# A change to a kernel

A Trainium2 kernel in raw Bass. Each change is traced through the code before it is run; then its result is given, and at the end why.

## The inputs

From the reference program:

~~~python
D_MODEL = 1024
BATCH = 1
SEQ = 512
DEPTH = 1
DEC_BATCH = 1
DEC_SEQ = 1024
PAST_LEN = 128
H_RET = 8
DK_RET = 64
DV_RET = 64
RET_CHUNK = 128
H_MLA = 4
MLA_Q_RANK = 256
MLA_KV_RANK = 128
MLA_NOPE = 128
MLA_ROPE = 64
MLA_V = 128
Q_BLOCK = 128
ROPE_BASE = 10000.0
D_MIX = H_RET * DV_RET + H_MLA * MLA_V
D_IN = 2 * H_RET * DK_RET + 2 * H_RET * DV_RET + MLA_Q_RANK + MLA_KV_RANK + MLA_ROPE
N_GROUPS = 4
EXPERTS_PER_GROUP = 8
N_EXPERTS = N_GROUPS * EXPERTS_PER_GROUP
TOP_K = 2
D_EXPERT = 512
MOE_BLOCK = 128
EPS = 1e-6
kernel_name = 'hymba_retnet_mla_hmoe_encoder'
_drawn_inputs = setup_inputs
def setup_inputs(seed: int = 0) -> dict:
    key = jax.random.key(seed)
    ks = jax.random.split(key, 20)
    f32 = jnp.float32
    nrm = lambda k, shape, scale: jax.random.normal(k, shape, f32) * scale
    base_decay = -(5.0 + jnp.arange(H_RET, dtype=f32)) * math.log(2.0)
    return {
        'x_prompt': nrm(ks[0], (BATCH, SEQ, D_MODEL), 1.0),
        'x_sample': nrm(ks[1], (DEC_BATCH, DEC_SEQ, D_MODEL), 1.0),
        'g_mix': 1.0 + nrm(ks[2], (DEPTH, D_MODEL), 0.01),
        'w_in': nrm(ks[3], (DEPTH, D_MODEL, D_IN), D_MODEL ** -0.5),
        'ret_log_decay': base_decay[None, None, :] + nrm(ks[4], (DEPTH, 2, H_RET), 0.1),
        'ret_gn_g': 1.0 + nrm(ks[5], (DEPTH, H_RET * DV_RET), 0.01),
        'mla_q_norm_g': 1.0 + nrm(ks[6], (DEPTH, MLA_Q_RANK), 0.01),
        'w_q_up': nrm(ks[7], (DEPTH, MLA_Q_RANK, H_MLA * (MLA_NOPE + MLA_ROPE)), MLA_Q_RANK ** -0.5),
        'mla_kv_norm_g': 1.0 + nrm(ks[8], (DEPTH, MLA_KV_RANK), 0.01),
        'w_kv_up': nrm(ks[9], (DEPTH, MLA_KV_RANK, H_MLA * (MLA_NOPE + MLA_V)), MLA_KV_RANK ** -0.5),
        'w_out': nrm(ks[10], (DEPTH, D_MIX, D_MODEL), D_MIX ** -0.5),
        'g_ffn': 1.0 + nrm(ks[11], (DEPTH, D_MODEL), 0.01),
        'w_router_group': nrm(ks[12], (DEPTH, D_MODEL, N_GROUPS), D_MODEL ** -0.5),
        'w_router_expert': nrm(ks[13], (DEPTH, D_MODEL, N_EXPERTS), D_MODEL ** -0.5),
        'w_exp_gate': nrm(ks[14], (DEPTH, N_EXPERTS, D_MODEL, D_EXPERT), D_MODEL ** -0.5),
        'w_exp_up': nrm(ks[15], (DEPTH, N_EXPERTS, D_MODEL, D_EXPERT), D_MODEL ** -0.5),
        'w_exp_down': nrm(ks[16], (DEPTH, N_EXPERTS, D_EXPERT, D_MODEL), D_EXPERT ** -0.5),
        'g_final': 1.0 + nrm(ks[17], (D_MODEL,), 0.01),
    }
def setup_inputs(seed=0):
    import zlib
    import numpy as np
    out = dict(_drawn_inputs(seed))
    spreads = {}
    factors = {'g_mix': 3.03,
     'ret_gn_g': 5.763,
     'mla_q_norm_g': 8.0,
     'mla_kv_norm_g': 7.256,
     'g_ffn': 3.097,
     'g_final': 5.744}
    for name, (base, spread) in spreads.items():
        noise = np.random.default_rng([zlib.crc32(name.encode()), seed]).standard_normal(out[name].shape)
        drawn = base * np.exp(spread * noise) if base else spread * noise
        out[name] = __import__('jax').numpy.asarray(drawn.astype(out[name].dtype))
    for name, factor in factors.items():
        out[name] = (out[name] * factor).astype(out[name].dtype)
    return out
~~~

## The kernel

This version passes the check below. Parts that the changes do not touch are left out, as marked.

~~~python
from contextlib import ExitStack
import numpy as np
import concourse.bass as bass
from concourse import mybir
F32 = mybir.dt.float32
F32R = mybir.dt.float32r
BF16 = mybir.dt.bfloat16
I32 = mybir.dt.int32
U32 = mybir.dt.uint32
ALU = mybir.AluOpType
ACT = mybir.ActivationFunctionType
AX = mybir.AxisListType
# ... lines 13 to 16 left out
TILES = 12
TOK = TILES * P
HR, DR = 8, 64
# ... lines 20 to 25 left out
M_KT, M_V, M_CT = 0, 512, 1024
M_W = 1536
# ... lines 28 to 30 left out
        self.eng, self.sem, self.per, self.base, self.n = eng, sem, per, 0, 0
# ... lines 32 to 44 left out
    for half in (0, 1):
        body(0, half, False)
    with eng.Fori(1, tiles // 2 - 1) as r:
        for half in (0, 1):
            body(r, half, False)
    for half in (0, 1):
# ... lines 51 to 64 left out
def phase_sem(nc, sems, name):
    sems.append(nc.alloc_semaphore(name))
    return sems[-1]
SPACE_WORDS = 36504
class Space:
    KEYS, WORK, Q_HI, Q_LO, VALUES = 0, 8192, 12288, 17920, 14336
    ST, PARTS, TABS, KV, TURNED_HI, TURNED_LO = 14336, 18944, 19968, 23040, 25088, 29184
    ROPE, IDENT, ABSORB, SMALL = 33280, 34816, 34944, 36480
    def __init__(self, nc, base, shared, acc):
        self.nc, self.base, self.shared, self.acc = nc, base, shared, acc
        self.absorb, self.ident = self.words("absorb", Space.ABSORB, W_VT), self.words("ident", Space.IDENT, P)
        self.rope = self.words("rope", Space.ROPE, TILES * 2 * DR).rearrange("p (t a d) -> p t a d", t=TILES, a=2)
    def words(self, name, first, count, dt=F32):
        return self.nc.alloc_sbuf_tensor_at(name, [P, count], dt, offset=self.base + 4 * first)[:, :]
    def rounded(self, name, first, count):
        return self.words(name, first, count, F32R)
    def bank(self, i, count=1):
        return self.acc[:, 512 * i:512 * (i + count)]
def phase_project(nc, block, sems, space, lat, x_all, x_turned_all, w_in, g_mix, g_q, g_kv, rope, ident_d, log_decay, gn_g, dist_d, index_d, span_d,
                  mid, mixT, w_cat):
    shared, absorb, ident = space.shared, space.absorb, space.ident
    with ExitStack() as ctx:
        def sem(name):
            return phase_sem(nc, sems, "a_" + name)
        words, rounded = space.words, space.rounded
# ... lines 90 to 93 left out
        w_lo = [rounded("a_w_lo2", Space.KEYS + 4096, 4096), rounded("a_w_lo1", Space.KEYS, 4096), shared[:, 3 * KD * 512:4 * KD * 512]]
        w_lo = [half.rearrange("p (k n) -> p k n", k=KD) for half in w_lo]
        x_row, x_turned = words("a_x_row", Space.WORK, D), words("a_x_turned", Space.WORK + D, D)
        xT_hi = rounded("a_xT_hi", Space.WORK + 2 * D, 2 * D).rearrange("p (a n) -> p a n", a=2)
        xT_lo = rounded("a_xT_lo", Space.Q_HI, 2 * D).rearrange("p (a n) -> p a n", a=2)
        st = [absorb[:, t * 512:(t + 1) * 512] for t in range(3)]
        st += [words(f"a_st{t}", Space.ST + t * 512, 512) for t in range(N - 3)]
        st = [state.rearrange("p (h d) -> p h d", h=HR) for state in st]
        part1, part2 = words("a_part1", Space.PARTS, 512), words("a_part2", Space.PARTS + 512, 512)
        tok = words("a_tok", Space.TABS, 1024).rearrange("p (h a d) -> p h a d", h=HR, a=2)
        wqT = words("a_wqT", Space.TABS + 1024, 1024).rearrange("p (h i) -> p h i", h=HR)
        dmat = words("a_dmat", Space.TABS + 2048, 1024).rearrange("p (a b i) -> p a b i", a=2, b=HR // 2)
        kv = words("a_kv", Space.KV, 2048).rearrange("p (a n) -> p a n", a=2)
        qd, qs = (words(("a_qd", "a_qs")[i], Space.TURNED_HI + 1024 * i, 1024).rearrange("p (h i) -> p h i", h=HR) for i in range(2))
        late = [words(f"a_late{i}", Space.TURNED_HI + 2048 + 512 * i, 512) for i in range(4)]
        late += [words(f"a_late{4 + i}", Space.TURNED_LO + 2048 + 512 * i, 512) for i in range(2)]
        c_tok, ct = (words(("a_c_tok", "a_ct")[i], Space.TURNED_LO + 512 * i, 512) for i in range(2))
        gn_row, gq_row = words("a_gn_row", Space.TURNED_LO + 1024, RW), words("a_gq_row", Space.TURNED_LO + 1536, QRANK)
        gkv_row = words("a_gkv_row", Space.TURNED_LO + 1792, KVRANK)
        rope_sb = space.rope
        small = Map(words("a_small", Space.TURNED_LO + 3072, 1024), 0)
# ... lines 115 to 124 left out
        stage = late
        gate = late[0:2]
        sc = words("a_sc", Space.TURNED_HI + 3072, 1024).rearrange("p (a b i) -> p a b i", a=2, b=HR // 2)
# ... lines 128 to 134 left out
        bank = [space.bank(i) for i in range(8)]
# ... lines 136 to 141 left out
        def piece(m):
            g, k = m // KD, m % KD
            c0, w = COLS[g]
            return k, slice(c0, c0 + w), w_hi[:, SLOT[g], k, 0:w], w_lo[SLOT[g]][:, k, 0:w], stage[m % NST][:, 0:w]
# ... lines 146 to 151 left out
        s_pk, s_turn, s_krot, s_kw, s_kt, s_ktev = (sem(n) for n in ("pk", "turn", "krot", "kw", "kt", "ktev"))
# ... lines 153 to 157 left out
        s_ps, s_sc, s_o, s_osq, s_var, s_ort, s_rs, s_nrm = (
            sem(n) for n in ("ps", "sc", "o", "osq", "var", "ort", "rs", "nrm"))
        s_ret, s_rt, s_rtev = sem("ret"), sem("rt"), sem("rtev")
        s_pc, s_csq, s_croot, s_cinv, s_crs, s_kr, s_krr, s_ctok, s_ct, s_ctev = (
            sem(n) for n in ("pc", "csq", "croot", "cinv", "crs", "kr", "krr", "ctok", "ct", "ctev"))
        s_cst = lat.s_cst
# ... lines 164 to 179 left out
        s_rst = lat.s_rst
        @block.sync
        def _(sp):
# ... lines 183 to 196 left out
            def keep_kv(t):
                sp.wait_ge(s_ktev, t + 1)
                sp.wait_ge(s_vc, t + 1)
                sp.dma_start(mid[t][:, 0:1024], kv[:, t % 2, :]).then_inc(s_kvst[t % 2], 16)
            def load_kv(t):
# ... lines 202 to 206 left out
                sp.dma_start(kv[:, t % 2, :], mid[t][:, 0:1024]).then_inc(s_kv[t % 2], 16)
# ... lines 208 to 220 left out
                    load_row(n + 1)
                load_x(n + 2)
                keep_kv(n - 1)
            keep_kv(N - 1)
            load_kv(0)
            load_kv(1)
            for t in range(N):
                if t == 4:
                    sp.wait_ge(s_o, 3)
                    sp.dma_start(absorb, w_cat[:, 0:W_VT]).then_inc(lat.s_absorb, 16)
                if t + 2 < N:
                    load_x(N + t + 2)
                    if t:
                        load_kv(t + 1)
                elif t + 1 < N:
                    load_kv(t + 1)
# ... lines 237 to 243 stand in the diff
        @block.gpsimd
        def _(pool):
            nc.gpsimd.memset(eps[:], EPS).then_inc(s_eps, 1)
            pool.dma_start(rope_sb[:].rearrange("p t a d -> p t (a d)"),
                           rope.rearrange("t p a d -> p t (a d)")).then_inc(s_tabs, 16)
            pool.dma_start(dist, dist_d).then_inc(s_tabs, 16)
            pool.dma_start(spans, span_d).then_inc(s_tabs, 16)
            pool.dma_start(index[:], index_d).then_inc(s_tabs, 16)
            pool.dma_start(rate[:].rearrange("p a h -> p (a h)"),
                           log_decay.rearrange("a h -> (a h)").partition_broadcast(P)).then_inc(s_tabs, 16)
            for a in range(2):
                pool.dma_start(rate2[a * DR:(a + 1) * DR, :], log_decay[a].partition_broadcast(DR)).then_inc(s_tabs, 16)
            pool.dma_start(gq_row[:], g_q.partition_broadcast(P)).then_inc(s_tabs, 16)
            pool.dma_start(gkv_row[:], g_kv.partition_broadcast(P)).then_inc(s_tabs, 16)
            pool.dma_start(gn_row[:], gn_g.partition_broadcast(P)).then_inc(s_tabs, 16)
            w_v = w_in.rearrange("(p k) n -> p k n", k=KD)
# ... lines 260 to 280 left out
            lat.lower_tile(pool, 0)
            keep(N - 2)
            for t in range(1, 4):
                lat.lower_tile(pool, t)
            finish(N - 1)
            lat.lower_tile(pool, 4)
# ... lines 287 to 301 left out
        def _(pe):
# ... lines 303 to 380 left out
            def turn_latent(t):
# ... lines 382 to 385 left out
                ins.then_inc(s_ct, 1)
# ... lines 387 to 437 left out
        def _(act):
# ... lines 439 to 543 left out
            def take_latent(t):
                act.wait_ge(s_ct, t + 1)
                if t:
                    act.wait_ge(s_cst, 16 * t)
                nc.scalar.copy(ct[:], pT[:]).then_inc(s_ctev, 1)
# ... lines 549 to 576 left out
            for t in range(N):
# ... lines 578 to 580 left out
                    for m in range(G * KD, (G + 1) * KD):
                        split_w(m)
                if t >= 2:
                    take_turned(t - 2)
                latent_norm(t)
                take_queries(t, 0)
                if t:
                    square_out(t - 1)
                if t + 1 < N:
                    hi_of_x(N + t + 1)
                if t:
                    root_out(t - 1)
                take_queries(t, 1)
                if t == N - 1:
                    lat.upper_absorb(act)
                take_gate(t)
                take_latent(t)
# ... lines 598 to 604 stand in the diff
        def _(dve):
            def lo_of_x(n):
                dve.wait_ge(s_hi, n + 1)
                nc.vector.tensor_tensor(xT_lo[:, n % 2, :], x_turned, xT_hi[:, n % 2, :].bitcast(F32),
                                        ALU.subtract).then_inc(s_lo, 1)
            def split_w(m):
                k, _, hi, lo, raw = piece(m)
                dve.wait_ge(s_whi, m + 1)
                nc.vector.scalar_tensor_tensor(out=lo, in0=raw, scalar=g_col[:, k:k + 1], in1=hi.bitcast(F32),
                                               op0=ALU.mult, op1=ALU.subtract).then_inc(s_wlo, 1)
            def invert(t):
                one = slice(t, t + 1)
                dve.wait_ge(s_root, t + 1)
                nc.vector.reciprocal(rstd[:, one], root[:, one]).then_inc(s_rstd, 1)
            def center(t):
                v3 = kv[:, t % 2, 512:1024].rearrange("p (h d) -> p h d", h=HR)
                dve.wait_ge(s_vev, t + 1)
# ... lines 622 to 627 left out
            def rotate(n, src):
                t = n % N
                cos, sin = (rope_sb[:, t, a, :].unsqueeze(1).broadcast_to([P, HR, DR]) for a in range(2))
                x3, a3, b3 = (y.rearrange("p (h d) -> p h d", h=HR) for y in (src, part1[:], part2[:]))
                one = rstd[:, t:t + 1]
                dve.wait_ge(s_tabs, 160)
                dve.wait_ge(s_rstd, t + 1)
                nc.vector.scalar_tensor_tensor(out=a3, in0=x3, scalar=one, in1=cos, op0=ALU.mult, op1=ALU.mult)
                nc.vector.scalar_tensor_tensor(out=b3[:, :, 0:HW], in0=x3[:, :, HW:DR], scalar=one,
                                               in1=sin[:, :, 0:HW], op0=ALU.mult, op1=ALU.mult)
                nc.vector.scalar_tensor_tensor(out=b3[:, :, HW:DR], in0=x3[:, :, 0:HW], scalar=one,
                                               in1=sin[:, :, HW:DR], op0=ALU.mult, op1=ALU.mult).then_inc(s_turn, 1)
                dve.wait_ge(s_turn, n + 1)
                if n < N:
                    return nc.vector.tensor_tensor(k_tok, part1[:], part2[:], ALU.add)
                a4, b4 = (y.unsqueeze(2).broadcast_to([P, HR, 2, DR]) for y in (a3, b3))
                return nc.vector.tensor_tensor(tok[:], a4, b4, ALU.add)
            def turn_keys(t):
# ... lines 646 to 651 left out
                rotate(t, pK[t % 2][:]).then_inc(s_krot, 1)
# ... lines 653 to 695 left out
            def turn_queries(t):
# ... lines 697 to 704 left out
                rotate(N + t, pQ[:]).then_inc(s_qrot, 1)
# ... lines 706 to 722 left out
            def latent(t):
                dve.wait_ge(s_croot, t + 1)
                if t:
                    dve.wait_ge(s_ctok, t)
                    dve.wait_ge(s_ct, t)
# ... lines 728 to 821 left out
            lat.lower_absorb(dve)
            decayed(N - 1, 1)
            lat.lower_rest(dve)
            spread(N - 1)
            normalise(N - 1)
        return turn_last, take_last, bank_of_turned, bank_of_outputs
OUT_HI = ((15, 18), (16, 19), (11, 3), (0, 1), (2, 4), (14, 17), (26, 27), (10, 30))
OUT_LO = ((21, 24), (22, 25), (13, 8), (5, 6), (7, 9), (20, 23), (29, 28), (12, 31))
def out_piece(shared, table, k, c):
    first = table[k][c] * 512
    return shared[:, first:first + 512]
SCALE = float(NOPE + ROPE) ** -0.5
class Latent:
    def __init__(self, nc, space, mid, w_cat, sem):
        self.nc, self.mid, self.w_cat = nc, mid, w_cat
        shared, words, rounded = space.shared, space.words, space.rounded
        self.absorb, self.w_raw = space.absorb, words("c_w_raw", Space.WORK, W_CAT - W_VT)
        self.w_hi, self.w_lo = shared[:, 0:W_CAT], shared[:, W_CAT:2 * W_CAT]
# ... lines 840 to 857 stand in the diff
    def upper_rest(self, act):
        act.wait_ge(self.s_w, 16)
        self.nc.scalar.copy(self.w_hi[:, W_VT:W_QR], self.w_raw[:, 0:512])
        self.nc.scalar.activation(self.w_hi[:, W_QR:W_CAT], self.w_raw[:, 512:1024], ACT.Copy,
                                  scale=SCALE).then_inc(self.s_whi, 1)
    def lower_absorb(self, dve):
        dve.wait_ge(self.s_whi, 1)
        self.nc.vector.tensor_tensor(self.w_lo[:, 0:W_VT], self.absorb, self.w_hi[:, 0:W_VT].bitcast(F32),
                                     ALU.subtract).then_inc(self.s_wlo, 1)
    def lower_rest(self, dve):
        self.nc.vector.memset(self.key_lo[DR:P, 1, :].bitcast(F32), 0.0).then_inc(self.s_zero, 1)
        dve.wait_ge(self.s_whi, 2)
        self.nc.vector.tensor_tensor(self.w_lo[:, W_VT:W_QR], self.w_raw[:, 0:512],
                                     self.w_hi[:, W_VT:W_QR].bitcast(F32), ALU.subtract)
        self.nc.vector.scalar_tensor_tensor(out=self.w_lo[:, W_QR:W_CAT], in0=self.w_raw[:, 512:1024], scalar=SCALE,
# ... lines 873 to 887 stand in the diff
                                     ALU.subtract)
        self.nc.gpsimd.tensor_tensor(self.key_lo[0:DR, 1, cols], x3[0:DR, 3, :],
                                     self.key_hi[0:DR, 1, cols].bitcast(F32), ALU.subtract).then_inc(self.s_clo, 1)
def phase_latent(nc, block, sems, space, lat, w_out, mixT, turn_last, take_last, bank_of_turned, bank_of_outputs):
    with ExitStack() as ctx:
        def sem(name):
            return phase_sem(nc, sems, "c_" + name)
        shared, words, rounded = space.shared, space.words, space.rounded
        ident = space.ident
        angles = space.rope
        work = words("c_work", Space.WORK, 4096)
        w_hi, w_lo, absorb, w_raw = lat.w_hi, lat.w_lo, lat.absorb, lat.w_raw
        m_hi, m_lo = shared[:, 5120:6144], shared[:, 6144:7168]
        cq_hi, cq_lo, key_hi, key_lo = lat.cq_hi, lat.cq_lo, lat.key_hi, lat.key_lo
        v_hi, v_lo = (rounded(("c_v_hi", "c_v_lo")[i], Space.VALUES + TOK * i, TOK).rearrange("p (t d) -> p t d", t=TILES) for i in range(2))
        q_hi, q_lo = (rounded(name, first, 2048).rearrange("p (g s) -> p g s", g=4)
                      for name, first in (("c_q_hi", Space.Q_HI), ("c_q_lo", Space.Q_LO)))
        qr = [shared[:, 13312:16384].rearrange("p (h s) -> p h s", h=2),
              rounded("c_qr", Space.TABS, 2 * TOK).rearrange("p (h s) -> p h s", h=2)]
        pT3_hi, pT3_lo = (rounded(name, first, 4096).rearrange("p (k s) -> p k s", k=8)
                          for name, first in (("c_pT_hi", Space.TURNED_HI), ("c_pT_lo", Space.TURNED_LO)))
        rot_flat = words("c_rot", Space.KV, 2048)
        rot = rot_flat.rearrange("p (a t h d) -> p a t h d", a=2, t=2, h=HM)
        oT = [words("c_oT0", Space.KEYS + 4 * TOK + 1536, 512), words("c_oT1", Space.VALUES + 2 * TOK, 512)]
        nmax, total, share = (words(name, Space.SMALL + 8 * i, 2) for i, name in enumerate(("c_nmax", "c_total", "c_share")))
# ... lines 913 to 916 left out
        ps = [space.bank(0, 2), space.bank(2, 2)]
        pt, pz, po = space.bank(4, 2), space.bank(6), space.bank(7)
        side = [ps[0][:, 512:1024], ps[1][:, 512:1024]]
        s_oraw = [sem(f"oraw{i}") for i in range(2)]
        s_ohi, s_olo = sem("ohi"), sem("olo")
        s_whi, s_wlo, s_clo, s_zero = lat.s_whi, lat.s_wlo, lat.s_clo, lat.s_zero
        s_m, s_mhi, s_mlo = sem("m"), sem("mhi"), sem("mlo")
        s_v, s_vhi, s_vlo = sem("v"), sem("vhi"), sem("vlo")
        s_q, s_qhi, s_qlo = sem("q"), sem("qhi"), sem("qlo")
        s_r, s_turn, s_rot, s_rhi, s_rlo = sem("r"), sem("turn"), sem("rot"), sem("rhi"), sem("rlo")
        s_a, s_aev = sem("a"), sem("aev")
# ... lines 928 to 935 left out
        halves = [SEQS[s][1] // 4 for s, _, _, _ in units]
        done = [sum(halves[:u]) for u in range(NU + 1)]
        def banks(u):
            return [0, 1] if halves[u] == 2 else [u % 2]
        def bank_free(u, i):
            for v in range(u - 1, -1, -1):
                if banks(u)[i] in banks(v):
                    return done[v] + banks(v).index(banks(u)[i]) + 1
            return 0
        weighed = [sum(2 if s else 1 for s, _, _ in groups[:g]) for g in range(NG_ + 1)]
        def slot(g, i):
            return 4 * (g % 2) if g < HM else 4 * i
        def slot_read(g):
            return weighed[g - 1] if 2 <= g < HM else weighed[g] if g >= HM else 0
        def q_bank(g):
            return ps[g // 2][:, (g % 2) * 512:(g % 2 + 1) * 512] if g < HM else side[g - HM] if g < HM + 2 else pz[:]
# ... lines 952 to 962 stand in the diff
                if i < 2:
                    sp.wait_ge(s_rot, 6)
                    sp.wait_ge(s_a, 12)
                else:
                    sp.wait_ge(s_olo, i - 1)
                first = RW + i * P if i < HM else (i - HM) * P
                sp.dma_start(o_raw[i % 2], w_out[first:first + P, :]).then_inc(s_oraw[i % 2], 16)
            def keep_out(g):
                _, h, b = groups[g]
# ... lines 972 to 978 stand in the diff
            load_out(0)
            load_out(1)
            keep_out(2)
            load_out(2)
            keep_out(3)
            keep_out(4)
            load_out(3)
            keep_out(5)
            keep_out(6)
            load_out(4)
            keep_out(7)
            keep_out(8)
            load_out(5)
            load_out(6)
            keep_out(9)
            load_out(7)
# ... lines 995 to 999 left out
        def _(pool):
            for t in range(5, TILES):
                lat.lower_tile(pool, t)
            pool.wait_ge(lat.s_rst, 16 * TILES)
        @block.tensor
        def _(pe):
            def values(i):
                b, low = i // 2, i % 2
                pe.wait_ge(s_clo, 4 * b + 4)
                if i == 2:
                    pe.wait_ge(s_aev, 11)
                elif i == 3 or i == 5:
                    pe.wait_ge(s_vhi, b + 1)
                elif i == 4:
                    pe.wait_ge(s_vlo, 2)
                src = key_lo if low else key_hi
                for j in range(4):
                    c0 = (4 * b + j) * P
                    ins = pe.transpose(v_bank(i)[:, j * P:(j + 1) * P], src[:, 0, c0:c0 + P].bitcast(F32), ident[:])
                ins.then_inc(s_v, 1)
            def queries(g):
                _, h, b = groups[g]
                pe.wait_ge(s_mlo, h // 2 + 1)
# ... lines 1023 to 1028 stand in the diff
                    pe.wait_ge(s_aev, 2 + 2 * g)
                elif g >= 6:
                    pe.wait_ge(s_flo, g - 5)
                cols = slice(b * 512, (b + 1) * 512)
                for k in range(2):
                    c0 = (2 * h + k) * P
                    ins = three_passes(pe, q_bank(g), m_hi[:, c0:c0 + P], m_lo[:, c0:c0 + P], cq_hi[:, k, cols],
                                       cq_lo[:, k, cols], k == 0, k == 1)
                ins.then_inc(s_q, 1)
# ... lines 1038 to 1050 stand in the diff
                        c0 = W_QR + k * 256
                        ins = three_passes(pe, r_bank(n)[:, j * 256:(j + 1) * 256], cq_hi[:, k, cols],
                                           cq_lo[:, k, cols], w_hi[:, c0:c0 + 256], w_lo[:, c0:c0 + 256],
                                           k == 0, k == 1)
                ins.then_inc(s_r, 1)
            def turn(n):
                pe.wait_ge(s_rlo, n + 1)
# ... lines 1058 to 1066 stand in the diff
                    for i in range(2):
                        for j in range(2):
                            c0 = (2 * i + j) * P
                            ins = pe.transpose(turned(n, half)[:, c0:c0 + P], rot[:, n % 2, j, 2 * half + i, :], ident[:])
                    ins.then_inc(s_a, 1)
            def fold(h, c):
                pe.wait_ge(s_olo, h + 1)
                if h == 0 and c == 0:
                    pe.wait_ge(s_vlo, 3)
                elif h == 3 and c == 1:
                    pe.wait_ge(s_flo, 7)
                else:
                    pe.wait_ge(s_qlo, 2 * h + c + 6)
                rows = slice(W_VT + h * P, W_VT + (h + 1) * P)
                cols = slice(c * 512, (c + 1) * 512)
                three_passes(pe, pz[:], w_hi[:, rows], w_lo[:, rows], w_hi[:, cols], w_lo[:, cols],
                             True, True).then_inc(s_f, 1)
            def scores(u):
                s, h, b, j = units[u]
                g = u // 4
                first, tiles = SEQS[s]
# ... lines 1088 to 1094 stand in the diff
                for c in range(tiles // 4):
                    out = ps[u % 2][:, c * 512:(c + 1) * 512]
                    k = slice(first * P + c * 512, first * P + (c + 1) * 512)
                    three_passes(pe, out, q_hi[:, g % 4, q], q_lo[:, g % 4, q], key_hi[:, 0, k], key_lo[:, 0, k],
                                 True, False)
                    pe.matmul(out, qr[h // 2][:, h % 2, qcols], key_hi[:, 1, k], start=False, stop=False)
                    ins = pe.matmul(out, qr[h // 2][:, h % 2, qcols], key_lo[:, 1, k], start=False, stop=True)
                ins.then_inc(s_s, 1)
            def transposes(u, part):
                pe.wait_ge(s_pn, u + 1)
                for i, c in list(enumerate(banks(u)))[part]:
                    if bank_free(u, i):
                        pe.wait_ge(s_plo, bank_free(u, i))
                    else:
                        pe.wait_ge(s_aev, 4)
                    for k in range(4):
                        ins = pe.transpose(pt[:, c * 512 + k * P:c * 512 + (k + 1) * P],
                                           pn_sb[u % 2][:, (4 * i + k) * P:(4 * i + k + 1) * P], ident[:])
                    ins.then_inc(s_pt, 1)
            def weigh(g, part):
# ... lines 1115 to 1120 left out
                else:
                    pe.wait_ge(s_turn, 1)
                pe.wait_ge(s_vlo, 1 if s == 0 else 3)
                for k in range(4 * part, 4 * part + 4):
                    ins = three_passes(pe, po[:], v_hi[:, first + k, :], v_lo[:, first + k, :],
                                       pT3_hi[:, at + k, :], pT3_lo[:, at + k, :], k == 0, k == tiles - 1)
                ins.then_inc(s_o, 1)
            def weigh_last(pair):
# ... lines 1129 to 1132 left out
                for k in range(tiles):
                    ins = three_passes(pe, po[:, cols], v_hi[:, first + k, :], v_lo[:, first + k, :],
                                       pT3_hi[:, k, cols], pT3_lo[:, k, cols], k == 0, k == tiles - 1)
                ins.then_inc(s_o, 1)
            def prepare(u):
                if u in (0, 1):
                    rotary(u + 2)
                elif u in (3, 5, 7, 9):
                    turn((u + 1) // 2)
                elif u in (4, 6):
                    rotary(u // 2 + 2)
# ... lines 1144 to 1147 left out
            def aside(u):
                if u % 4 == 0 and 20 <= u <= 40:
                    queries(u // 4 + 1)
                elif u % 4 == 1 and 21 <= u <= 41:
                    fold((u - 17) // 8, (u - 17) // 4 % 2)
                elif u == 16:
                    fold(0, 0)
                elif u == 44:
                    fold(3, 1)
            pe.wait_ge(s_wlo, 1)
            for h in range(HM):
                for k in range(2):
                    c0, n0 = (2 * h + k) * P, W_QN + h * 256 + k * P
                    keys = slice(W_KT + h * P, W_KT + (h + 1) * P)
                    ins = three_passes(pe, pt[:, c0:c0 + P], w_hi[:, n0:n0 + P], w_lo[:, n0:n0 + P],
                                       w_hi[:, keys], w_lo[:, keys], True, True)
# ... lines 1164 to 1174 stand in the diff
            queries(3)
            turn(0)
            turn(1)
            scores(0)
            scores(1)
            for u in range(NU):
                if u + 2 < NU:
                    scores(u + 2)
                if u % 4 == 0:
                    aside(u)
                if u > 4 * HM and u % 4 == 0:
                    weigh(u // 4 - 1, 0)
                prepare(u)
                transposes(u, slice(0, 1))
                if u > 4 * HM and u % 4 == 0:
                    aside(u + 1)
# ... lines 1191 to 1198 left out
        def _(act):
# ... lines 1200 to 1203 left out
            def take_values(b):
                act.wait_ge(s_v, 2 * b + 1)
                nc.scalar.copy(v_hi[:, 4 * b:4 * b + 4, :].rearrange("p t d -> p (t d)"),
                               v_bank(2 * b)[:]).then_inc(s_vhi, 1)
# ... lines 1208 to 1212 left out
            def rot_hi(n):
                act.wait_ge(s_rot, n + 1)
                x = rot[:, n % 2, :, :, DR:2 * DR].rearrange("p t h d -> p (t h) d")
                nc.scalar.copy(rot[:, n % 2, :, :, 0:DR].rearrange("p t h d -> p (t h) d").bitcast(F32R),
                               x).then_inc(s_rhi, 1)
            def take_turned(n):
                for half in range(2):
                    act.wait_ge(s_a, 2 * n + half + 1)
                    nc.scalar.copy(qr[half][:, :, 2 * n * P:2 * (n + 1) * P],
                                   turned(n, half).rearrange("p (h i) -> p h i", h=2)).then_inc(s_aev, 1)
# ... lines 1223 to 1237 left out
            def take_fold(h, c):
                act.wait_ge(s_f, 2 * h + c + 1)
                act.wait_ge(s_rot, 6)
                act.wait_ge(s_s, (0, 0, 24, 32)[h])
                nc.scalar.copy(out_piece(shared, OUT_HI, HM + h, c), pz[:]).then_inc(s_fhi, 1)
            def expo(u):
# ... lines 1244 to 1250 left out
                nc.scalar.activation(p_sb[u % 2][:, 0:S], ps[u % 2][:, 0:S], ACT.Exp, bias=nmax[:, one],
# ... lines 1252 to 1262 left out
            def take_out(g):
# ... lines 1264 to 1266 left out
                nc.scalar.copy(oT[g % 2], po[:]).then_inc(s_oev, 1)
            def prepare(u):
                if u == 0:
                    split_tile(8)
                elif u == 1:
                    split_tile(9)
                    rot_hi(2)
                elif u == 2:
                    split_tile(10)
                elif u == 3:
                    take_turned(2)
                    rot_hi(3)
                elif u == 4:
                    split_tile(11)
                elif u == 5:
                    take_turned(3)
                    rot_hi(4)
                elif u == 7:
                    take_turned(4)
                    rot_hi(5)
# ... lines 1287 to 1295 left out
                    split_mix(2)
            def between(u):
                if u in (20, 28, 36):
                    split_out(u // 8 - 1)
                elif u in (40, 44):
                    split_mix(u // 4 - 10)
            def aside(u):
                if u % 4 == 0 and 20 <= u <= 40:
                    take_queries(u // 4 + 1)
                elif u % 4 == 1 and 21 <= u <= 41:
                    take_fold((u - 17) // 8, (u - 17) // 4 % 2)
                elif u == 16:
                    take_fold(0, 0)
                elif u == 44:
                    take_fold(3, 1)
            def split_tile(t):
# ... lines 1312 to 1332 stand in the diff
                if u + 1 < NU:
                    expo(u + 1)
                if u % 4 == 0:
                    aside(u)
                take_hi(u, slice(0, 1))
                if u > 4 * HM and u % 4 == 0:
                    aside(u + 1)
                    between(u)
                if u >= 4 and u % 4 == 0:
                    take_out(u // 4 - 1)
                take_hi(u, slice(1, 2))
                prepare(u)
            split_mix(3)
            take_out(NG_ - 1)
        @block.vector
        def _(dve):
# ... lines 1349 to 1358 left out
            def take_queries(g):
                dve.wait_ge(s_qhi, g + 1)
                nc.vector.tensor_tensor(q_lo[:, g % 4, :], q_bank(g), q_hi[:, g % 4, :].bitcast(F32),
                                        ALU.subtract).then_inc(s_qlo, 1)
            def rotate(n):
                dve.wait_ge(s_r, n + 1)
                if n == 0:
                    dve.wait_ge(s_whi, 1)
                if n >= 2:
                    dve.wait_ge(s_a, 2 * n - 2)
                if n:
                    dve.wait_ge(s_rot, n)
                x4 = r_bank(n).rearrange("p (t h d) -> p t h d", t=2, h=HM)
                hw = DR // 2
                turn = angles[:, 2 * n:2 * n + 2]
                cos, sin = (turn[:, :, a, :].unsqueeze(2).broadcast_to([P, 2, HM, DR]) for a in range(2))
                nc.vector.tensor_tensor(part1, x4, cos, ALU.mult)
                nc.vector.tensor_tensor(part2[:, :, :, 0:hw], x4[:, :, :, hw:DR], sin[:, :, :, 0:hw], ALU.mult)
                nc.vector.tensor_tensor(part2[:, :, :, hw:DR], x4[:, :, :, 0:hw], sin[:, :, :, hw:DR],
                                        ALU.mult).then_inc(s_turn, 1)
                dve.wait_ge(s_turn, n + 1)
                nc.vector.tensor_tensor(rot[:, n % 2, :, :, DR:2 * DR], part1, part2, ALU.add).then_inc(s_rot, 1)
            def rot_lo(n):
                dve.wait_ge(s_rhi, n + 1)
                hi, lo = (rot[:, n % 2, :, :, a * DR:(a + 1) * DR] for a in range(2))
                nc.vector.tensor_tensor(lo, lo, hi, ALU.subtract).then_inc(s_rlo, 1)
# ... lines 1385 to 1394 left out
            def take_fold(h, c):
                dve.wait_ge(s_fhi, 2 * h + c + 1)
                nc.vector.tensor_tensor(out_piece(shared, OUT_LO, HM + h, c), pz[:],
                                        out_piece(shared, OUT_HI, HM + h, c).bitcast(F32), ALU.subtract).then_inc(s_flo, 1)
            def peak(u):
                S = SEQS[units[u][0]][1] * P
                dve.wait_ge(s_s, u + 1)
                nc.vector.tensor_reduce(nmax[:, u % 2:u % 2 + 1], ps[u % 2][:, 0:S], AX.X, ALU.max,
# ... lines 1403 to 1413 left out
            def take_lo(u):
                j = u % 4
                if u == 4:
                    dve.wait_ge(lat.s_rst, 16 * TILES)
# ... lines 1418 to 1431 left out
            def prepare(u):
                if u == 1:
                    rotate(2)
                elif u == 2:
                    rot_lo(2)
                elif u == 3:
                    rotate(3)
                elif u == 4:
                    rot_lo(3)
                elif u == 5:
                    rotate(4)
                elif u == 6:
                    rot_lo(4)
                elif u == 7:
                    rotate(5)
                elif u == 8:
                    rot_lo(5)
                elif u in (10, 11):
                    take_queries(u - 6)
                elif u in (13, 15):
                    take_values(u // 2 - 5)
                elif u % 4 == 0 and 20 <= u <= 40:
                    take_queries(u // 4 + 1)
                if u % 4 == 0 and 16 <= u <= 44:
                    take_fold((u - 16) // 8, (u - 16) // 4 % 2)
                if u == 14:
                    split_out(0)
            take_m(0)
# ... lines 1460 to 1472 stand in the diff
            for u in range(NU):
                normalize(u)
                if u:
                    take_lo(u - 1)
                if u + 2 < NU:
                    peak(u + 2)
                prepare(u)
            split_mix(2)
            take_lo(NU - 1)
            split_mix(3)
NE, NG, EPG = 32, 4, 8
FE = 512
ROWS = TILES * P
MORE = 2 * ROWS // (P + 1)
AHEAD = 5
EARLY = 3
# ... lines 1489 to 1495 left out
class Map:
    def __init__(self, arena, start):
        self.arena, self.next = arena, start
    def at(self, shape, dt, offset):
# ... lines 1500 to 1502 left out
        words = count * (2 if dt == BF16 else 4) // 4
        view = self.arena[0:shape[0], offset // 4:offset // 4 + words]
# ... lines 1505 to 1518 left out
class Experts:
    def __init__(self, shared, split, plain, even_lo, odd_gate, odd_rest, x_late, sem):
# ... lines 1521 to 1537 left out
        self.late, self.mid = ([sb([P, 2], I32) for _ in range(2)] for _ in range(2))
# ... lines 1539 to 1563 left out
def phase_mix(nc, block, sems, shared, split, plain, acc, ex, mixT, x_all, g_ffn, w_rg, w_re, ident_d, route_d, blocks_d, x_mid,
              h_rows, table, s_tick, s_tock, w_exp):
    with ExitStack() as ctx:
        def sem(name):
            return phase_sem(nc, sems, "d_" + name)
# ... lines 1569 to 1581 left out
        before, ones = route[:, 2 * NE:2 * NE + P], route[:, 2 * NE + P:]
# ... lines 1583 to 1605 left out
        po = [acc[:, 1024 * i:1024 * (i + 1)] for i in range(2)]
# ... lines 1607 to 1610 left out
        s_mhi, s_mlo, s_po, s_x2, s_sq, s_root, s_rstd, s_h = (
            sem(n) for n in ("mhi", "mlo", "po", "x2", "sq", "root", "rstd", "h"))
# ... lines 1613 to 1694 left out
        def _(pe):
            def project(t, half, b, ks):
# ... lines 1697 to 1699 left out
                for k in ks:
                    rows = slice(k * P, (k + 1) * P)
                    ins = three_passes(pe, po[half][:, b * 512:(b + 1) * 512], mT_hi[:, half, rows],
# ... lines 1703 to 1785 left out
        def _(dve):
# ... lines 1787 to 1837 left out
            def tile(r, half, last):
# ... lines 1839 to 1843 left out
                nc.vector.tensor_tensor(x2[:, half, :], po[half], xr[:, half, :], ALU.add).then_inc(s_x2, 1)
# ... lines 1845 to 1904 left out
def phase_experts(nc, block, sems, split, plain, acc, ex, w_exp, h_rows, table, s_tick, x_mid, g_final, out, s_normed, count_blocks,
                  enter_last, entered):
    KF = FE // P
    with ExitStack() as ctx:
        def sem(name):
            return phase_sem(nc, sems, "e_" + name)
        ident, w_hi, w_lo, raw = ex.ident, ex.w_hi, ex.w_lo, ex.raw
        lists, late, mid, code, xg, y_sb, gate = ex.lists, ex.late, ex.mid, ex.code, ex.xg, ex.y_sb, ex.gate
# ... lines 1913 to 1918 left out
        py, px = acc[:, 0:1024], acc[:, 2048:3072]
# ... lines 1920 to 1934 left out
        diag, both = h_sb[:, 0:P], h_sb[:, P:2 * P]
# ... lines 1936 to 1997 left out
        def _(pool):
# ... lines 1999 to 2024 left out
            for n in range(NE - 4):
# ... lines 2026 to 2030 left out
                if n + 2 >= NE - 4:
                    nc.gpsimd.tensor_copy(mid[half], lists[:, n + 2, :]).then_inc(s_coded, 1)
# ... lines 2033 to 2044 left out
            def take_list(r, half):
# ... lines 2046 to 2050 left out
                nc.gpsimd.tensor_copy(code[half], mid[half][:, 0:1])
                nc.gpsimd.tensor_copy(gate[half], mid[half][:, 1:2].bitcast(F32)).then_inc(s_copied, 1)
                pool.wait_ge(s_copied, n + 1)
            last = last_pair(pool)
            with pool.Fori(NE // 2 - 2, last) as r:
                for half in range(2):
# ... lines 2057 to 2066 left out
                    nc.gpsimd.tensor_copy(mid[half], late[half][:]).then_inc(s_coded, 1)
# ... lines 2068 to 2337 left out
def build(nc, d, out):
    def scratch(name, shape, dt=F32):
        return nc.dram_tensor("s_" + name, shape, dt, kind="Internal").ap()
    mid = scratch("mid", (TILES, P, M_W))
# ... lines 2342 to 2345 left out
    with ExitStack() as ctx:
        s_tick, s_tock = (ctx.enter_context(nc.semaphore(n)) for n in ("tick", "tock"))
        shared_base = (nc.sbuf_base + 31) // 32 * 32
        shared = ctx.enter_context(nc.sbuf_tensor("shared", [P, SHARED_WORDS], F32R))
        with ExitStack() as first:
            sems = phase_sems(nc, first)
            base = (nc.sbuf_base + 31) // 32 * 32
            first.enter_context(nc.sbuf_tensor("space", [P, SPACE_WORDS + 16], F32))
            space = Space(nc, base, shared, first.enter_context(nc.psum_tensor("pa", [P, 4096], F32)))
            lat = Latent(nc, space, mid, d["w_cat"], lambda name: phase_sem(nc, sems, "c_" + name))
            block = first.enter_context(nc.Block())
            rest = phase_project(nc, block, sems, space, lat, d["x"], d["x_turned"], d["w_in"], d["g_mix"], d["g_q"], d["g_kv"], d["rope"],
                                 d["ident"], d["log_decay"], d["gn_g"], d["dist"], d["index"], d["spans"], mid, mixT,
                                 d["w_cat"])
            phase_latent(nc, block, sems, space, lat, d["w_out"], mixT, *rest)
# ... lines 2361 to 2371 left out
        acc = ctx.enter_context(nc.psum_tensor("acc", [P, 4096], F32))
# ... lines 2373 to 2396 left out
~~~

## The check

Each version is built for the chip and then run in the instruction-level simulator with its race detector on. The run must end, and the outputs must be finite and agree with the reference within bounds. A version can fail by a data race, a semaphore race, a deadlock, NaN or inf, wrong values, a read of memory that it has not written, or a refusal by the build. The simulator fills memory that was never written with NaN and refuses most reads of bytes that still belong to an earlier tile. The race detector takes semaphore waits and drains, with what follows from them, as order. Queue order serves between TensorE's matmuls and transposes, except in the row-tile case below; on another engine it does not order a compute instruction's write after an earlier compute instruction's read, whatever the distance. It also counts as data races, when nothing orders them, two engines on one PSUM bank and 32-partition quadrant, reads included; two matmuls from different row tiles of one tiling mode into one bank and quadrant; and two Pool instructions in which different Q7 cores both read or both write the same 16 partitions, the cores being counted from each operand's start partition. A wait on an engine's compute instruction covers its earlier compute instructions. Most reads of SBUF or PSUM bytes last written under another tensor's name are refused, padding included.

## Change 1, to the kernel above

~~~diff
--- before.py
+++ after.py
@@ -237,7 +237,7 @@
                 else:
                     sp.wait_ge(s_pq, N)
                     lat.load_weights(sp)
-                    for i in range(3):
+                    for i in range(4):
                         lat.load_tile(sp, i)
                 sp.wait_ge(s_ctev, t + 1)
                 sp.dma_start(mid[t][:, M_CT:M_CT + 512], ct[:]).then_inc(s_cst, 16)
@@ -598,7 +598,8 @@
             lat.upper_tile(act, 0)
             take_turned(N - 2)
             lat.upper_rest(act)
-            lat.upper_tile(act, 1)
+            for t in range(1, 4):
+                lat.upper_tile(act, t)
             square_out(N - 1)
             root_out(N - 1)
         @block.vector
@@ -840,18 +841,21 @@
         self.cq_hi, self.cq_lo = (shared[:, n:n + 2 * TOK].rearrange("p (k s) -> p k s", k=2) for n in (7168, 10240))
         self.key_hi, self.key_lo = (rounded(("c_key_hi", "c_key_lo")[i], Space.KEYS + 2 * TOK * i, 2 * TOK).rearrange("p (k s) -> p k s", k=2)
                                     for i in range(2))
-        self.stage = [words(f"c_late{i}", Space.KEYS + 4 * TOK + 512 * i, 512) for i in range(3)]
+        self.stage = [words(f"c_late{i}", Space.KEYS + 4 * TOK + 512 * i, 512) for i in range(4)]
         self.s_absorb, self.s_w, self.s_whi, self.s_wlo = sem("absorb"), sem("w"), sem("whi"), sem("wlo")
-        self.s_ct = [sem(f"ct{i}") for i in range(3)]
+        self.s_ct = [sem(f"ct{i}") for i in range(4)]
         self.s_chi, self.s_clo, self.s_zero = sem("chi"), sem("clo"), sem("zero")
         self.s_cst, self.s_rst = sem("cst"), sem("rst")
     def load_weights(self, sp):
         sp.dma_start(self.w_raw, self.w_cat[:, W_VT:W_CAT]).then_inc(self.s_w, 16)
+    def staged(self, t):
+        return (t, 1) if t < 4 else ((t - 4) % 3, 2 + (t - 4) // 3)
     def load_tile(self, sp, t):
+        i = self.staged(t)[0]
         sp.wait_ge(self.s_cst, 16 * (t + 1))
-        if t >= 3:
-            sp.wait_ge(self.s_clo, t - 2)
-        sp.dma_start(self.stage[t % 3], self.mid[t][:, M_CT:M_CT + 512]).then_inc(self.s_ct[t % 3], 16)
+        if t >= 4:
+            sp.wait_ge(self.s_clo, t - 3 if t < 7 else t - 2)
+        sp.dma_start(self.stage[i], self.mid[t][:, M_CT:M_CT + 512]).then_inc(self.s_ct[i], 16)
     def upper_absorb(self, act):
         act.wait_ge(self.s_absorb, 16)
         self.nc.scalar.copy(self.w_hi[:, 0:W_VT], self.absorb).then_inc(self.s_whi, 1)
@@ -873,15 +877,16 @@
                                             in1=self.w_hi[:, W_QR:W_CAT].bitcast(F32), op0=ALU.mult,
                                             op1=ALU.subtract).then_inc(self.s_wlo, 1)
     def upper_tile(self, act, t):
-        act.wait_ge(self.s_ct[t % 3], 16 * (t // 3 + 1))
+        i, times = self.staged(t)
+        act.wait_ge(self.s_ct[i], 16 * times)
         cols = slice(t * P, (t + 1) * P)
-        x3 = self.stage[t % 3].rearrange("p (k i) -> p k i", k=4)
+        x3 = self.stage[i].rearrange("p (k i) -> p k i", k=4)
         self.nc.scalar.copy(self.cq_hi[:, :, cols], x3[:, 0:2, :])
         self.nc.scalar.copy(self.key_hi[:, :, cols], x3[:, 2:4, :]).then_inc(self.s_chi, 1)
     def lower_tile(self, pool, t):
         pool.wait_ge(self.s_chi, t + 1)
         cols = slice(t * P, (t + 1) * P)
-        x3 = self.stage[t % 3].rearrange("p (k i) -> p k i", k=4)
+        x3 = self.stage[self.staged(t)[0]].rearrange("p (k i) -> p k i", k=4)
         self.nc.gpsimd.tensor_tensor(self.cq_lo[:, :, cols], x3[:, 0:2, :], self.cq_hi[:, :, cols].bitcast(F32),
                                      ALU.subtract)
         self.nc.gpsimd.tensor_tensor(self.key_lo[:, 0, cols], x3[:, 2, :], self.key_hi[:, 0, cols].bitcast(F32),
@@ -952,11 +957,11 @@
         def v_bank(i):
             return side[0] if i == 1 else pz
         def r_bank(n):
-            return (po[:], pz[:], side[0], side[1], side[0], side[1])[n]
+            return (po[:], ps[1][:, 0:512], side[0], side[1], side[0], side[1])[n]
         def turned(n, half):
-            if n < 2:
+            if n == 0:
                 return pt[:, half * 512:(half + 1) * 512]
-            return pz[:] if half == 0 else side[n % 2]
+            return pz[:] if half == 0 else side[n % 2 if n > 1 else 0]
         @block.sync
         def _(sp):
             def load_out(i):
@@ -972,7 +977,7 @@
                 sp.wait_ge(s_oev, g + 1)
                 sp.dma_start(mixT.rearrange("t p (e i) -> e p t i", e=8)[4 + h][:, 4 * b:4 * b + 4, :],
                              oT[g % 2].rearrange("p (t i) -> p t i", t=4)).then_inc(s_ost[g % 2], 16)
-            for t in range(3, TILES):
+            for t in range(4, TILES):
                 lat.load_tile(sp, t)
             keep_out(0)
             keep_out(1)
@@ -1023,6 +1028,8 @@
                 pe.wait_ge(s_clo, 4 * b + 4)
                 if g == 1:
                     pe.wait_ge(s_vlo, 1)
+                elif g == 2:
+                    pe.wait_ge(s_rot, 2)
                 elif g == 3:
                     bank_of_outputs(pe)
                 elif g in (4, 5):
@@ -1038,13 +1045,12 @@
             def rotary(n):
                 pe.wait_ge(s_wlo, 2)
                 pe.wait_ge(s_clo, 2 * n + 2)
-                if n == 1:
-                    pe.wait_ge(s_vhi, 1)
-                elif 2 <= n < 4:
+                if 2 <= n < 4:
                     pe.wait_ge(s_qlo, 2 * n - 2)
-                else:
-                    if n:
-                        pe.wait_ge(s_aev, 2 * n - 2)
+                if n == 2:
+                    pe.wait_ge(s_aev, 4)
+                elif n >= 4:
+                    pe.wait_ge(s_aev, 2 * n - 2)
                 for j in range(2):
                     for k in range(2):
                         cols = slice((2 * n + j) * P, (2 * n + j + 1) * P)
@@ -1058,9 +1064,10 @@
                 if n == 0:
                     pe.wait_ge(s_mlo, 2)
                 elif n == 1:
-                    pe.wait_ge(s_aev, 2)
+                    pe.wait_ge(s_vhi, 1)
+                    pe.wait_ge(s_qlo, 2)
                 elif n == 2:
-                    pe.wait_ge(s_turn, 2)
+                    pe.wait_ge(s_aev, 3)
                 else:
                     pe.wait_ge(s_aev, 2 * n - 1)
                 for half in range(2):
@@ -1088,7 +1095,7 @@
                 if u >= 2:
                     pe.wait_ge(s_exp, u - 1)
                 pe.wait_ge(s_qlo, g + 2 if u == 17 else g + 1)
-                pe.wait_ge(s_aev, 4 if s == 0 else 12)
+                pe.wait_ge(s_aev, 2 * (j // 2) + h // 2 + 1 if s == 0 else 12)
                 pe.wait_ge(s_clo, first + tiles)
                 pe.wait_ge(s_zero, 1)
                 q, qcols = slice(j * P, (j + 1) * P), slice(b * 512 + j * P, b * 512 + (j + 1) * P)
@@ -1164,11 +1171,11 @@
                 if h % 2 == 1:
                     ins.then_inc(s_m, 1)
             rotary(0)
+            rotary(1)
             bank_of_turned(pe)
             values(0)
             values(1)
             queries(0)
-            rotary(1)
             queries(1)
             turn_last(pe)
             queries(2)
@@ -1312,21 +1319,19 @@
                 lat.upper_tile(act, t)
             take_m(0)
             take_m(1)
-            split_tile(2)
-            split_tile(3)
+            split_tile(4)
             take_values(0)
+            rot_hi(0)
             take_queries(0)
-            rot_hi(0)
+            split_tile(5)
             take_queries(1)
             take_last(act)
+            rot_hi(1)
             take_queries(2)
+            split_tile(6)
             take_queries(3)
-            rot_hi(1)
-            split_tile(4)
-            split_tile(5)
             take_turned(0)
             take_turned(1)
-            split_tile(6)
             split_tile(7)
             expo(0)
             for u in range(NU):
@@ -1460,13 +1465,13 @@
             take_m(1)
             rotate(0)
             take_values(0)
+            rotate(1)
             take_queries(0)
             rot_lo(0)
             take_queries(1)
-            rotate(1)
+            rot_lo(1)
             take_queries(2)
             take_queries(3)
-            rot_lo(1)
             dve.wait_ge(lat.s_cst, 16 * TILES)
             peak(0)
             peak(1)
~~~

### Trace

1. The hunks, in order.
- SP now loads four latent tiles at the last project step.
- ACT runs `upper_tile` 1..3 before `square_out(N - 1)`.
- `Latent` gets a fourth stage at KEYS+7680, a fourth `s_ct`, `staged(t)` and new `s_clo` thresholds.
- `r_bank(1)` moves from pz to `ps[1][:, 0:512]`. `turned(1, ·)` moves from pt to pz and side[0].
- SP's later loop starts at tile 4.
- `queries(2)` waits `s_rot` 2. The waits of `rotary` and `turn` change.
- `scores` for s == 0 waits `s_aev` at 2*(j//2)+h//2+1 instead of 4.
- The PE, ACT and DVE preludes are reordered.

2. Stage slots. `staged` gives tiles 0..3 slots 0..3, first use. Tile 4 gives (0,2), 5 (1,2), 6 (2,2), 7 (0,3), 10 (0,4) and 11 (1,4). Slot 0 serves tiles 0, 4, 7 and 10, so waits of 16, 32, 48 and 64 match its increments.
The reload waits are: tile 4 on `s_clo` 1, tile 6 on 3, tile 7 on 5 (tile 4 consumed), and tile 11 on 9 (tile 8, slot 1, consumed). Each names the slot's previous holder. `lower_tile` itself waits on `s_chi`, so ACT's read is covered too.

3. Does the new stage share bytes? KEYS + 4*1536 + 1536 = 7680, the first word of `c_oT0`. Only tile 3 uses stage 3. `take_out(0)` copies `po` after the weighing; `weigh` waits `s_vlo` 1, and `values` waits `s_clo` 4, which is tile 3's `lower_tile`. The DMA into 7680..8191 overlays piece k = 7 of `a_w_lo2`, where stages 0..2 overlay k = 4..6 behind the same `s_pq` N wait. A group that has been projected has read k = 7 as well. Closed.

4. Earlier `upper_tile(2)` and `(3)`. They write shared 7424..7679 and 8960..9215, and key_hi columns 256..511, after ACT's `take_latent(N - 1)`. They lie in the same weight slots that tiles 0 and 1 already overwrite at that point. Pool's order is unchanged: `lower_tile` 1..3, `finish(N - 1)`, `lower_tile` 4. No loop forms, since loads 0..3 need `s_cst` of at most 64.

5. Bank 2 for `rotary(1)`. Its waits are `s_wlo` 2 and `s_clo` 4. The first covers DVE through `lower_rest`, the second covers ACT through `take_turned(N - 2)` and `upper_tile(3)`. The project-phase bank map is in left-out lines, so whether bank 2 has a later reader there is not visible. Afterwards `queries(2)` overwrites bank 2 behind `s_rot` 2, which follows `rotate(1)`.

6. `turn(1)` into pz and bank 1. pz held `values(0)`, read by ACT, and `s_vhi` 1 covers it. Bank 1 held `queries(1)`, read by ACT and then DVE, and `s_qlo` 2 covers both. `turn(2)` waits `s_aev` 3, the copy of turned(1,0). `rotary(2)` into bank 1 waits `s_qlo` 2 and `s_aev` 4. `rotary(4)` waits `s_aev` 6 and `rotary(5)` waits 8. All match the last readers.

7. Does the prelude lock up? PE: rotary 0, rotary 1, values 0/1, queries 0, queries 1, turn_last, queries 2, queries 3, turn 0, turn 1, scores 0, scores 1. DVE: rotate 0, values, rotate 1, q0, rot_lo 0, q1, rot_lo 1, q2, q3. ACT: split 4, values, rot_hi 0, q0, split 5, q1, take_last, rot_hi 1, q2, split 6, q3, turned 0, turned 1, split 7. Each wait points at an earlier item in another list. Split 7 needs `s_clo` 5, which needs only split 4 and Pool's `finish`. No cycle appears.

8. Does the looser `s_aev` in `scores` still cover the operand? Column j of `qr[h // 2]` is written by take_turned(j//2), half h//2, whose count is 2*(j//2)+h//2+1. For u = 0 that is 1, for u = 2 it is 3, and for u = 15 it is 4. The data in qr is covered.

9. Does it still cover the output bank? `scores(u)` writes `ps[u % 2][:, c * 512:(c + 1) * 512]`. At u = 1, c = 0 this is ps[1] columns 0..511, bank 2. The same bank is `q_bank(2)`, filled by `queries(2)`. Its readers are ACT `take_queries(2)` and DVE's `nc.vector.tensor_tensor(q_lo[:, g % 4, :], q_bank(g), ...)`, which increments `s_qlo` to 3.

10. The waits PE holds before `scores(1)`: in `scores`, `s_qlo` g+1 = 1, `s_aev` 1, `s_clo` 4, `s_zero` 1, and no `s_exp` since u < 2. Earlier in `turn(1)`: `s_rlo` 2, `s_vhi` 1, `s_qlo` 2. In `turn(0)`: `s_rlo` 1, `s_mlo` 2. `s_aev` 1 comes from ACT after its own take_queries(2) and (3), so ACT's read is ordered.
For DVE the highest points reached are `s_qlo` 2 and `s_rlo` 2. The new DVE list puts `rot_lo(1)` before `take_queries(2)`, so `s_rlo` 2 says nothing of `s_qlo` 3.

11. What ordered this in the old code? `rot_lo(1)` followed `take_queries(3)` on DVE, so `turn(1)`'s `s_rlo` 2 wait implied `s_qlo` 4. Moving `rot_lo(1)` up removed that.
Could ACT carry the order? `aev` 1 follows ACT's `take_queries(3)`, `split_tile(6)` (`s_ct[2]` 32) and `rot_hi(1)` (`s_rot` 2). None depends on DVE's third query subtraction. `bank_of_outputs` in `queries(3)` guards project work that precedes all of this. ACT's `take_queries` is in left-out lines, but it feeds `s_qhi`, on which DVE's read waits. For g = 2 and 3, any wait there on DVE's `s_qlo` 3 would have to come at g = 3, where `q_hi` has its own slot 3 and the bank differs.

12. So the DVE read of bank 2 in `take_queries(2)` and PE's write in `scores(1)` are on two engines, same bank, all four quadrants, with no semaphore path. The Trainium skill's PSUM page calls for semaphore guarding by bank and quadrant, because the hardware does not arbitrate. `scores(0)` on bank 0 is safe through `s_qlo` 1. Bank 3 is not written by scores at s = 0, and `rotary(3)` waits `s_qlo` 4.

13. Weighing. Slots, counts, turned banks and queue orders hold. The one definite fault is the missing order between `scores(1)` and DVE's `take_queries(2)` on bank 2. Even where timing keeps the values right, a detector that takes only waits as order should report it. The forecast is a data race. The unseen bank map for `rotary(1)` is a second, lesser risk of the same kind.

Verdict before the run: it fails with a data race (chance of passing: 7 in 100).

### Result

The version failed with a data race.

~~~text
PsumBankConflict: PSUM bank conflict (core 0): PE WRITE(pa) and the earlier DVE READ(pa) both use PSUM bank 2, partitions 0-31, and nothing orders them: the earlier instruction is DVE instruction #474 and engine PE is only synchronized with DVE instructions through #473.
Prior Instruction I-7603 : DVE TensorTensor wait:S[c_qhi]>=3 out=[dt.float32r@c_q_lo_5062_set+1024:[[2048, 128], [1, 512]]] in=[dt.float32@pa_set+1024:[[4096, 128], [1, 512]], dt.float32@c_q_hi_5061_set+1024:[[2048, 128], [1, 512]]] op=AluOpType.subtract  update:S[c_qlo]++1
Current Instruction I-5313 :  PE Matmult wait:S[c_zero]>=1 out=[dt.float32@pa_set+1024:[[4096, 128], [1, 512]]] in=[dt.float32r@c_key_hi_53_set:[[3072, 128], [1, 512]], dt.float32r@c_q_hi_5061_set+128:[[2048, 128], [1, 128]]] start_tensor_calc=True stop_tensor_calc=False tile_size=(128, 128) tile_position=(0, 0) 
~~~

## Trying a fix

Steps 10 to 12 found this fault. PE I-5313 is `scores(1)` writing bank 2 at pa_set+1024. DVE #474, I-7603, is `take_queries(2)` reading it and raising `c_qlo` to 3. PE is ordered only through #473, so `scores(1)` needs `s_qlo` 3.

~~~diff
--- before.py
+++ after.py
@@ -1095,5 +1095,5 @@
                 if u >= 2:
                     pe.wait_ge(s_exp, u - 1)
-                pe.wait_ge(s_qlo, g + 2 if u == 17 else g + 1)
+                pe.wait_ge(s_qlo, 3 if u == 1 else g + 2 if u == 17 else g + 1)
                 pe.wait_ge(s_aev, 2 * (j // 2) + h // 2 + 1 if s == 0 else 12)
                 pe.wait_ge(s_clo, first + tiles)
~~~

At u = 1 the wait now covers DVE's read of bank 2, the last reader of `queries(2)`. No cycle forms: PE issues `queries(2)` before `scores(1)`, and DVE's subtraction needs only ACT's copy. Bank 0 keeps `s_qlo` 1, and bank 3 keeps `s_qlo` 4 in `rotary(3)`. The waits on banks 1 and 6 match their last readers. The remaining risk is a later fault resting on left-out lines that the old `s_aev` 4 wait covered; it looks small. Chance of passing: 87 in 100.

The patched version passed the check.

The run confirms that the race is gone and no other is reported; the patched version was not run on a chip. The patch cures the fault and keeps the whole change, giving up only the overlap of `scores(1)` with the bank 2 read. The same wait in `turn(1)` would also do, but earlier. "DVE's subtraction needs only ACT's copy" is too narrow: DVE must first pass `rot_lo(1)`, which waits `dve.wait_ge(s_rhi, n + 1)`.

## Why change 1 failed

Two engines on one bank and quadrant need order: the check says so, and so does the Trainium skill's PSUM page. Before the change, `rot_lo(1)` after `take_queries(3)` made `turn(1)`'s wait imply it. By that page an overlap on a chip raises `PSUM_COLLISION` and mostly spoils the read, and a write that lands early would feed scores into `q_lo`. Harm is therefore possible on a chip; not run.

The trace in hindsight. The forecast was right, by the right cause; steps 10 to 12 decided it and hold. Step 11 rested partly on ACT's `take_queries`, which is left out. The message settles that no path ran through it.

Step 5 left the project-phase bank map open for `rotary(1)` in bank 2. The patched version keeps that placement and passes, so the checker finds no conflict there. The same pass agrees with steps 2 to 4, 7 and 8 on stage slots, absence of a cycle and the looser `s_aev`. The trace named no second definite fault.

To carry over. When a prelude is reordered across engines, list for each reused PSUM bank and quadrant the last access, read or write, on every engine and check that the next access by another engine is still ordered after it, by its own wait or through earlier ones; an order implied only by a later instruction's semaphore disappears when that instruction moves ahead of the access.
